# A change to a kernel

A Trainium2 kernel in raw Bass. Each change is traced through the code before it is run; then its result is given, and at the end why.

## The inputs

From the reference program:

~~~python
D_MODEL = 2048
BATCH = 1
SEQ = 256
DEPTH = 1
MIX_DIM = D_MODEL
RWKV_HEAD = 64
RWKV_DIM = MIX_DIM // 2
RWKV_HEADS = RWKV_DIM // RWKV_HEAD
RWKV_DECAY_LORA = max(32, int(round(1.8 * RWKV_DIM ** 0.5 / 32)) * 32)
RWKV_AAA_LORA = max(32, int(round(1.8 * RWKV_DIM ** 0.5 / 32)) * 32)
RWKV_MV_LORA = max(32, int(round(0.6 * RWKV_DIM ** 0.5 / 32)) * 32)
RWKV_GATE_LORA = max(32, int(round(0.6 * RWKV_DIM ** 0.8 / 32)) * 32)
RWKV_GN_EPS = RWKV_HEAD * 1e-5
RWKV_L2_EPS = 1e-12
GDN_HEAD = 128
GDN_V_DIM = MIX_DIM - RWKV_DIM
GDN_V_HEADS = GDN_V_DIM // GDN_HEAD
GDN_QK_HEADS = GDN_V_HEADS // 2
GDN_QK_DIM = GDN_QK_HEADS * GDN_HEAD
GDN_CONV = 4
GDN_CHUNK = 64
GDN_L2_EPS = 1e-6
GDN_NORM_EPS = 1e-6
D_FF = -(-8 * D_MODEL // (3 * 256)) * 256
NORM_EPS = 1e-5
N_RWKV_IN = 3 * RWKV_DIM + RWKV_DECAY_LORA + RWKV_AAA_LORA + RWKV_GATE_LORA
N_GDN_IN = 2 * GDN_QK_DIM + 2 * GDN_V_DIM + 2 * GDN_V_HEADS
N_IN = N_RWKV_IN + N_GDN_IN
N_MIXERS = 4
EPS = 1e-6
def setup_inputs(seed=0):
    out = dict(first_inputs(seed))
    for name, value in second_inputs(seed + 1).items():
        if name != "x":
            out[name + "_2"] = value
    return out
def setup_inputs(seed=0):
    import zlib
    import numpy as np
    out = dict(_drawn_inputs(seed))
    spreads = {}
    factors = {'rwkv_w_up': 25.684,
     'rwkv_a0': 2.918,
     'rwkv_k_k': 12.072,
     'rwkv_r_k': 2.847,
     'rwkv_ln_b': 5.388,
     'ffn_conv_b_2': 8.0}
    for name, (base, spread) in spreads.items():
        noise = np.random.default_rng([zlib.crc32(name.encode()), seed]).standard_normal(out[name].shape)
        drawn = base * np.exp(spread * noise) if base else spread * noise
        out[name] = __import__('jax').numpy.asarray(drawn.astype(out[name].dtype))
    for name, factor in factors.items():
        out[name] = (out[name] * factor).astype(out[name].dtype)
    return out
~~~

## The kernel

This version passes the check below. Parts that the changes do not touch are left out, as marked.

~~~python
from contextlib import ExitStack
import concourse.bass as bass
from concourse import mybir
F32 = mybir.dt.float32
F32R = mybir.dt.float32r
ALU = mybir.AluOpType
ACT = mybir.ActivationFunctionType
AX_X = mybir.AxisListType.X
P = 128
T = 256
D = 2048
KT = D // P
# ... lines 13 to 15 left out
NT = T // P
UNIT = 2048
RAW_SLOTS, HI_SLOTS = 4, 2
GROUP = 8
UG = KT // 2
# ... lines 21 to 23 left out
A_HEADS = 16
# ... lines 25 to 46 left out
COL, _c = {}, 0
for _pack in PACKS:
    for _name, _rows in _pack:
        COL[_name] = _c
        _c += _rows
VEC_COLS = _c
def build(nc, io, out):
    with ExitStack() as ctx:
        sems, counts = {}, {}
        def S(name):
            if name not in sems:
                sems[name] = ctx.enter_context(nc.semaphore(name))
            return sems[name]
        def tick(ins, name, by=1):
            ins.then_inc(S(name), by)
            counts[name] = counts.get(name, 0) + by
            return counts[name]
        def waiter(engine):
            seen = {}
            def got(name, by=1):
                seen[name] = seen.get(name, 0) + by
                engine.wait_ge(S(name), seen[name])
# ... lines 69 to 71 left out
        def at(name, shape, offset, dt=F32):
            return nc.alloc_sbuf_tensor_at(name, shape, dt, offset=offset)
# ... lines 74 to 81 left out
        ident = at("ident", [P, P], o); o += 512
        ones = at("ones", [P, P], o); o += 512
        headones = at("headones", [P, P], o); o += 512
        vec = at("vec", [P, VEC_COLS], o); o += (VEC_COLS * 4 + 63) // 64 * 64
        small = at("small", [P, 256], o); o += 1024
# ... lines 87 to 89 left out
        H = at("H", [P, 2, KT, T], h0, F32R); o += 32768
        r2 = o
# ... lines 92 to 98 left out
        assert r2 + 102192 <= masks and r2 + 90112 + 16600 <= end, (r2, masks, end)
        XIN = at("XIN", [P, NT, D], r2)
        VPACK = at("VPACK", [P, len(PACKS), P], r2 + 16384)
        NSQ = at("NSQ", [P, KT, T], r2)
        NSQ_H = at("NSQ_H", [P, KT, T], h0)
        PR = at("PR", [P, NTILES, TP], r2)
        a3 = r2 + 53056
# ... lines 106 to 122 left out
        R1 = at("R1", [P, PAIRS, P], r2 + T_R * TP * 4 + 16)
        UU = at("UU", [P, PAIRS, P], r2 + T_R * TP * 4 + 16 + 4096)
        LBR = at("LBR", [P, 16, 2, P], h0)
        LKR = at("LKR", [P, 16, 2, P], h0 + 16384)
        TT = at("TT", [P, 16, P], w0)
        TM = at("TM", [P, 16, P], w0 + 8192)
        PM = at("PM", [P, 16, P], w0 + 16384)
        LO = at("LO", [P, 16, P], w0 + 24576)
# ... lines 131 to 137 stand in the diff
        CV = at("CV", [P, 4, T], w0 + 45056)
        QC, KC, VC = QKVC[:, 0:4, :], QKVC[:, 4:8, :], QKVC[:, 8:16, :]
        QG = at("QG", [P, 8, T], a3 + 16384)
        KBE = at("KBE", [P, 16, P], a3 + 24576)
        KG = at("KG", [P, 16, P], a3 + 32768)
        U0 = at("U0", [P, 16, P], a3 + 40960)
        OG = at("OG", [P, 8, T], a3)
        WT = at("WT", [P, 16, P], a3 + 8192)
        GAM = at("GAM", [P, 16, P], r2)
        AT = at("AT", [P, 16, P], r2 + 8192)
        VB = at("VB", [P, 16, P], r2 + 16384)
# ... lines 149 to 157 left out
        COLS = at("COLS", [P, NT, P], h0 + 24576)
        GSQ = at("GSQ", [P, 8, T], a3 + 24576)
        HID = at("HID", [P, 2, FT, T], r2, F32R)
        f0 = r2 + 2 * FT * T * 4
        SG = at("SG", [P, 4, T], f0)
        HS = at("HS", [P, 4, T], f0 + 4096)
        UC = at("UC", [P, 8, T + 2], f0)
        YG = at("YG", [P, 4, T], f0 + 8256)
        YV = at("YV", [P, 4, T], f0 + 12352)
        assert f0 + 16448 <= end
# ... lines 168 to 178 stand in the diff
        ps = [ctx.enter_context(nc.psum_tensor(f"ps{i}", [P, 512], F32)) for i in range(8)]
        w_in, w_out = io["w_in"][0], io["w_out"][0]
        fox = io["fox_w_in_2"][0]
        wup2 = io["ffn_w_up_2"][0]
        U_MISC1, U_IN = 0, 4
        U_OUT = U_IN + 6 * UG
        U_FFN1 = U_OUT + 2 * UG
        U_DOWN1 = U_FFN1 + 11 * UG
        U_MISC2 = U_DOWN1 + FT
        U_FOX = U_MISC2 + 4
        U_OUT2 = U_FOX + 6 * UG
# ... lines 190 to 197 left out
        N_FOX = N_MISC2 + 8
        N_OUT2 = N_FOX + 48
        N_FFN2 = N_OUT2 + 16
# ... lines 201 to 206 left out
        bank_freed = S("bank_freed")
        tile_summed = S("tile_summed")
        FREE_UNITS, FREE_BANKS = RAW_SLOTS, 8
        def rows(w, k, c0, n):
            return w[k * P:(k + 1) * P, c0:c0 + n]
        def unit_cols(u):
            return 1536 if u < U_IN else 512 if U_MISC2 <= u < U_FOX else UNIT
# ... lines 214 to 216 left out
        def _(sp):
# ... lines 218 to 244 left out
            for n in range(NT):
                sp.dma_start(XIN[:, n, :], io["x"][0, n * P:(n + 1) * P, :]).then_inc(S(f"x_landed_{n}"), 16)
            sp.wait_ge(S("vpack_zeroed"), 1)
# ... lines 248 to 280 left out
            for part, c0 in ((0, 0), (1, N_RWKV)):
                stream(U_IN + part * 3 * UG, 3, lambda g, j, c0=c0: [
                    w_in[(2 * j + i) * P:(2 * j + i + 1) * P, bass.ds(g * 1024 + c0, 1024)] for i in range(2)])
# ... lines 284 to 296 left out
            stream_gate_up(U_FFN1, gate_up(io["ffn_w_gate"][0], io["ffn_w_up"][0], 0))
            stream_down(U_DOWN1, io["ffn_w_down"][0])
# ... lines 299 to 303 left out
            stream(U_FOX, 6, lambda g, j: [
                fox[(2 * j + i) * P:(2 * j + i + 1) * P, bass.ds(g * 1024, 1024)] for i in range(2)])
            fox_out = io["fox_w_out_2"][0]
# ... lines 307 to 309 left out
            stream_down(U_DOWN2, io["ffn_w_down_2"][0])
            for n in range(NT):
                for q in range(4):
                    sp.wait_ge(S(f"y_tokens_{n}"), q + 1)
                    sp.dma_start(out[0, n * P:(n + 1) * P, q * 512:(q + 1) * 512],
                                 OUTT[:, n, q * 512:(q + 1) * 512]).then_inc(S("y_stored"), 16)
            sp.wait_ge(S("y_stored"), 16 * 4 * NT)
        @block.gpsimd
        def _(pool):
            def sel(dst, pattern, base, mult, op=ALU.is_ge, fill=0.0):
# ... lines 320 to 325 stand in the diff
                ins = nc.gpsimd.memset(v[:, :, 288:384], 0.0)
            ins.then_inc(S("misc_zeroed"), 1)
            tick(nc.gpsimd.memset(ident[:], 0.0), "pool_step")
            tick(nc.gpsimd.memset(ones[:], 1.0), "pool_step")
            own(pool, "pool_step")
            nc.gpsimd.affine_select(out=ident[:], in_=ident[:], compare_op=ALU.not_equal, fill=1.0, base=0,
                                    pattern=[[-1, P]], channel_multiplier=1).then_inc(S("ident_made"), 1)
            for i, m in enumerate((2, 4, 8, 16, 32, 64)):
                tick(nc.gpsimd.memset(off[:, i, :], 1.0), "pool_step")
            tick(nc.gpsimd.memset(upper, 1.0), "pool_step")
            tick(nc.gpsimd.memset(upper_eq, 1.0), "pool_step")
            tick(nc.gpsimd.memset(lower1[:], 1.0), "pool_step")
            tick(nc.gpsimd.memset(chunk_go[:], 1.0), "pool_step")
            own(pool, "pool_step")
            tick(nc.gpsimd.memset(chunk_go[:].rearrange("p (c t) -> p c t", t=C)[:, :, 0:1], 0.0), "pool_step")
            for i, m in enumerate((2, 4, 8, 16, 32, 64)):
# ... lines 342 to 346 left out
            tick(nc.gpsimd.memset(small[:, 80:144], 0.0), "pool_step")
            tick(nc.gpsimd.memset(causal[:], 0.0), "pool_step")
            own(pool, "pool_step")
            tick(nc.gpsimd.memset(small[:, 95:96], 1.0), "pool_step")
            own(pool, "pool_step")
            tick(nc.gpsimd.memset(small[0:64, 126:127], 1.0), "pool_step")
            own(pool, "pool_step")
            tick(nc.gpsimd.memset(small[64:128, 127:128], 1.0), "pool_step")
            own(pool, "pool_step")
            sel(causal[:], [[-1, P]], 0, 1, fill=-1e30)
            pool.sem_inc(S("masks_made"), 1)
# ... lines 358 to 362 left out
            tick(nc.gpsimd.tensor_tensor(AR[:, :, 1, :], PR[:, T_R:T_R + PAIRS, PAD:TP], EG[:], ALU.mult), "pool_step")
            own(pool, "pool_step")
            tick(nc.gpsimd.memset(R1[:], 0.0), "pool_step")
            tick(nc.gpsimd.memset(UU[:], 0.0), "pool_step")
            own(pool, "pool_step")
            pool.sem_inc(S("r_hat_made"), 1)
# ... lines 369 to 377 left out
                    tick(nc.gpsimd.tensor_tensor(TT[:, s4, :], lt, each(off[:, 0, :]), ALU.mult), "pool_step")
                    tick(nc.gpsimd.tensor_tensor(LO[:, s4, :], lt, each(off[:, 1, :]), ALU.mult), "pool_step")
# ... lines 380 to 385 left out
                    tick(nc.gpsimd.tensor_tensor(sq[:, 0:n, :], sq[:, 0:n, :], sq[:, n:2 * n, :], ALU.add), "pool_step")
# ... lines 387 to 390 left out
        def _(act):
            A = nc.scalar.activation
            def hi(u_const, g=None, step=0):
                lv = 32 * (u_const // 4 + 1)
                uv = u_const - HI_SLOTS + 1 + FREE_UNITS
                if g is not None:
                    lv = g * (8 * step) + lv
                    uv = g * step + uv
                if g is None and u_const < 4:
                    act.wait_ge(landed[u_const], 48)
                else:
                    act.wait_ge(landed[u_const % 4], lv + 16)
                act.wait_ge(unit_used, uv)
                n = unit_cols(u_const)
                A(HIW[:, u_const % 2, 0:n], RAW[:, u_const % 4, 0:n], ACT.Copy).then_inc(hi_made, 1)
# ... lines 406 to 412 left out
            def group_phase(u0, groups, evac=None, n0=0):
                def rest(g):
                    for j in range(2, UG):
                        hi(u0 + j, g, UG)
                    hi(u0 + UG, g, UG)
                    if evac:
                        evac(g)
                    hi(u0 + UG + 1, g, UG)
                with act.Fori(0, groups) as g:
                    rest(g)
            def squares(n0, half, dst=None):
                for f in range(8 * half, 8 * half + 8):
                    act.wait_ge(bank_freed, n0 + f + 1 + FREE_BANKS)
                    A((dst or NSQ)[:, f, :], X[:, f, :], ACT.Square).then_inc(S("squared"), 1)
            def root(k):
                act.wait_ge(S("variance"), k + 1)
                A(rstd[:], rstd[:], ACT.Sqrt).then_inc(S("rooted"), 1)
            def high_parts(k):
                for e in range(8):
                    act.wait_ge(S("h_full"), 8 * HN[k] + e + 1)
                    A(H[:, 0, 2 * e:2 * e + 2, :], NSQ[:, 2 * e:2 * e + 2, :], ACT.Copy).then_inc(S("h_hi"), 1)
            def out_phase(u0, n0, k):
                for g in range(2):
                    u = u0 + g * UG
                    for j in range(2, UG + 1):
                        hi(u + j)
                    squares(n0, g)
                    if g == 1:
                        root(k)
                    hi(u + UG + 1)
                high_parts(k)
            got = waiter(act)
            for dst, src in ((WA_UP[0:64, :], io["rwkv_w_up"][0]), (WA_UP[64:128, :], io["rwkv_a_up"][0]),
# ... lines 446 to 453 stand in the diff
                A(X[:, 4 * q:4 * q + 4, 0:P], ps[q][:, :].rearrange("p (f t) -> p f t", f=4), ACT.Copy)\
                    .then_inc(S("x_tiles"), 1)
            hi(0)
            hi(1)
            act.wait_ge(S("x_tiles"), 8)
            for q in range(4):
                A(NSQ[:, 4 * q:4 * q + 4, :], X[:, 4 * q:4 * q + 4, :], ACT.Square).then_inc(S("squared"), 4)
            root(0)
            high_parts(0)
            hi(2)
            hi(3)
            hi(4)
            hi(5)
            group_phase(U_IN, 3)
            for g in (3, 4, 5):
                for j in range(2, UG + 2 if g < 5 else UG):
                    hi(U_IN + g * UG + j)
# ... lines 471 to 475 left out
                    if (g, j) == (5, 4):
                        got("kq_made")
                        A(KSQ[:], KQ[:], ACT.Square).then_inc(S("hr_sq"), 1)
            def head_root():
                got("hr_var")
                A(rstd[0:16], rstd[0:16], ACT.Sqrt).then_inc(S("hr_root"), 1)
            for name, dst, bias in (("w_lora", EG, "rwkv_w0"), ("a_lora", BH, "rwkv_a0")):
                for t in range(PAIRS):
# ... lines 484 to 486 left out
                    c = COL[bias] + t
                    ins = A(dst[:, t, :], ps[b][:, (t % 2) * T:(t % 2 + 1) * T], ACT.Sigmoid, bias=vec[:, c:c + 1])
                ins.then_inc(S(f"{name}_sigmoid"), 1)
            head_root()
            got("decay_summed")
            A(EG[:], GS[:], ACT.Exp, scale=-DECAY_RATE).then_inc(S("decay_exp"), 1)
            A(ENG[:], GS[:], ACT.Exp, scale=DECAY_RATE).then_inc(S("decay_exp"), 1)
            def heads4(b):
                return ps[b][:, :].rearrange("p (h t) -> p h t", h=4)
            def inversion(PM, beside=None):
                for lev in range(1, 6):
                    for b in range(4):
                        got("inv_p")
                        A(PM[:, 4 * b:4 * b + 4, :], heads4(2 * b), ACT.Copy).then_inc(S("inv_pm"), 1)
# ... lines 501 to 516 left out
            for n in range(NT):
                for i, dst in enumerate((VTOK, BTOK, KTOK)):
                    for hb in range(2):
                        got("tok_turned")
                        A(dst[:, 4 * hb:4 * hb + 4, :], heads4(2 * i + hb), ACT.Copy).then_inc(S("tok_made"), 1)
# ... lines 522 to 535 left out
            A(RN[:], BH[:], ACT.Square).then_inc(S("hr_sq"), 1)
# ... lines 537 to 539 left out
            A(GSQ[:], QKVC[:, 0:8, :], ACT.Square).then_inc(S("hr_sq"), 1)
            A(H[:, 0, 0:PAIRS, :], BH[:], ACT.Copy).then_inc(S("mix_hi"), 1)
# ... lines 542 to 544 left out
            A(a_log, a_log, ACT.Exp).then_inc(S("a_exp"), 1)
            got("softplus_abs")
            A(RWK[32:40, 1, :], RWK[32:40, 1, :], ACT.Exp, scale=-1.0).then_inc(S("softplus_exp"), 1)
            got("softplus_plus1")
            A(RWK[32:40, 1, :], RWK[32:40, 1, :], ACT.Ln).then_inc(S("softplus_ln"), 1)
# ... lines 550 to 552 left out
            A(k_left, COLS[:, :, 96:104], ACT.Exp).then_inc(S("cols_exp"), 1)
# ... lines 554 to 558 left out
            for n in range(NT):
                n8 = slice(8 * n, 8 * n + 8)
                got("gam_diff")
                A(GAM[:, n8, :], GAM[:, n8, :], ACT.Exp).then_inc(S("gam_exp"), 1)
# ... lines 563 to 574 left out
            for b in range(4):
                got("u0_summed")
                A(U0[:, 4 * b:4 * b + 4, :], heads4(b), ACT.Copy).then_inc(S("u0_out"), 1)
            for c in range(NCH):
                for hb in range(2):
                    got("o_summed")
                    A(OG[:, 4 * hb:4 * hb + 4, c * C:(c + 1) * C],
                      ps[4 + hb][:, 0:256].rearrange("p (h t) -> p h t", h=4), ACT.Copy).then_inc(S("o_out"), 1)
            got("o_out", 2 * NCH)
            A(GSQ[:], OG[:], ACT.Square).then_inc(S("hr_sq"), 1)
            head_root()
            got("yb_full")
            A(H[:, 0, PAIRS:KT, :], OG[:], ACT.Copy).then_inc(S("mix_hi"), 1)
            def ffn_phase(u0, evac, tail):
                for j in range(2, UG):
                    hi(u0 + j)
                with act.Fori(0, 10) as g:
                    hi(u0 + UG, g, UG)
                    evac(g)
                    for j in range(1, UG):
                        hi(u0 + UG + j, g, UG)
                        tail(g, j)
                hi(u0 + 11 * UG)
                evac(10)
                hi(u0 + 11 * UG + 1)
                for j in range(1, UG):
                    tail(10, j)
            def down(u0, n0=None, last=False):
                for half in range(2):
                    b = u0 + half * (FT // 2)
                    with act.Fori(0, 5) as i:
                        for j in range(4):
                            hi(b + 2 + j, i, 4)
                    if last and half:
                        return
                    hi(b + 22)
# ... lines 611 to 614 left out
                    hi(b + 23)
# ... lines 616 to 619 left out
            def tail_ffn1(g, j):
                if j == 1:
                    act.wait_ge(bank_freed, g * 8 + (N_FFN1 + 8 + FREE_BANKS))
                    A(HID[:, 0, bass.ds(g * 4, 4), :], HS[:], ACT.Copy).then_inc(S("hid_hi"), 1)
            hi(U_OUT)
            hi(U_OUT + 1)
            out_phase(U_OUT, N_OUT, 1)
            ffn_phase(U_FFN1, evac_ffn1, tail_ffn1)
            down(U_DOWN1, N_DOWN1)
            for f in range(KT):
                act.wait_ge(S("x_scaled"), f + 1)
                A(NSQ[:, f, :], X[:, f, :], ACT.Square).then_inc(S("squared"), 1)
            root(3)
            high_parts(3)
            hi(U_MISC2 + 2)
# ... lines 635 to 662 stand in the diff
                    if i < GROUP - 1:
                        act.wait_ge(tile_summed, g * 7 + (M_FFN2 + i + 1))
                    else:
                        act.wait_ge(unit_used, g * UG + (U_FFN2 + UG + FREE_UNITS))
                    if i == 0:
                        act.wait_ge(S("hid_made"), g + 12)
                    A(UC[:, i, 2:2 + T], ps[i][:, 0:T], ACT.Copy).then_inc(bank_freed, 1)
            def tail_ffn2(g, j):
# ... lines 671 to 673 left out
                elif j == 5:
                    act.wait_ge(S("hid_full"), g + 1)
                    A(HID[:, 0, bass.ds(g * 4, 4), :], YV[:], ACT.Copy).then_inc(S("hid_hi"), 1)
            ffn_phase(U_FFN2, evac_ffn2, tail_ffn2)
            down(U_DOWN2, last=True)
            for q in range(4):
                got("turned_a")
                A(OUTT[:, 0, q * 512:(q + 1) * 512], ps[q][:, :], ACT.Copy).then_inc(S("y_tokens_0"), 1)
        @block.vector
        def _(dve):
            V = nc.vector
            def step(ins):
                tick(ins, "dve_step")
            def settle():
                own(dve, "dve_step")
            def lo(u_const, g=None, stepu=0):
                v = u_const + 1
                dve.wait_ge(hi_made, v if g is None else g * stepu + v)
                n = unit_cols(u_const)
                V.tensor_tensor(LOW[:, u_const % 4, 0:n], RAW[:, u_const % 4, 0:n],
                                HIW[:, u_const % 2, 0:n].bitcast(F32), ALU.subtract).then_inc(lo_made, 1)
# ... lines 695 to 701 left out
            def group_phase(u0, groups, evac):
                with dve.Fori(0, groups) as g:
                    for j in range(2, UG):
                        lo(u0 + j, g, UG)
                    lo(u0 + UG, g, UG)
                    evac(g)
                    lo(u0 + UG + 1, g, UG)
# ... lines 709 to 735 left out
            c0 = 0
# ... lines 737 to 755 left out
            dve.sem_inc(bank_freed, FREE_BANKS)
# ... lines 757 to 764 left out
            for f in range(3):
                summed(0, f, U_IN, nf=3)
                V.tensor_copy(PR[:, f, PAD:TP], ps[f][:, 0:T]).then_inc(bank_freed, 6 if f == 2 else 1)
            lo(5)
            def evac_in(g):
                for f in range(GROUP):
                    summed(2, f, U_IN + UG, g)
                    V.tensor_copy(PR[:, bass.ds(g * 8 + (3 + f), 1), PAD:TP], ps[f][:, 0:T])\
                        .then_inc(bank_freed, 1)
# ... lines 774 to 799 left out
            dve.wait_ge(bank_freed, N_IN + 24 + FREE_BANKS)
# ... lines 801 to 813 left out
            def head_rsqrt(scale, eps, meanwhile=None):
                got("hr_sum")
                V.tensor_scalar(rstd[0:16], ps[0][0:16, 0:T], scale, eps, ALU.mult, ALU.add).then_inc(S("hr_var"), 1)
                if meanwhile:
                    meanwhile()
                got("hr_root")
                V.reciprocal(rstd[0:16], rstd[0:16]).then_inc(S("hr_inv"), 1)
            def pair_of(b):
                return ps[b][:, :].rearrange("p (a t) -> p a t", a=2)
# ... lines 823 to 864 left out
            dve.sem_inc(S("hats_made"), 1)
# ... lines 866 to 954 left out
            dve.sem_inc(S("y_normed"), 1)
            for t in range(PAIRS):
                cw, cb = COL["rwkv_ln_w"] + t, COL["rwkv_ln_b"] + t
# ... lines 958 to 971 left out
            dve.sem_inc(S("rows_zeroed"), 1)
# ... lines 973 to 980 left out
            dve.sem_inc(S("softplus_abs"), 1)
            step(V.tensor_scalar(RWK[g32, 0, :], RWK[g32, 0, :], 0.0, None, ALU.max))
            got("softplus_exp")
            V.tensor_scalar(RWK[g32, 1, :], RWK[g32, 1, :], 1.0, None, ALU.add).then_inc(S("softplus_plus1"), 1)
# ... lines 985 to 993 left out
            V.tensor_tensor(ROWS[96:104, :].rearrange("p (c j) -> p c j", j=C),
                            gc[:, :, C - 1:C].broadcast_to([8, NCH, C]), gc, ALU.subtract).then_inc(S("rows_made"), 1)
# ... lines 996 to 999 left out
            for q in range(4):
                got("hr_bc")
                s2 = QKVC[:, 2 * q:2 * q + 2, :]
# ... lines 1003 to 1008 left out
            V.tensor_copy(COLS[:], ps[4][:, 0:T].rearrange("p (n t) -> p n t", n=NT)).then_inc(S("cols_made"), 1)
# ... lines 1010 to 1036 left out
            for n in range(NT):
# ... lines 1038 to 1050 left out
                V.tensor_tensor(gTT[:, n8, :], gTT[:, n8, :], many(ident[:], 8), ALU.add).then_inc(S("gtt_start"), 1)
# ... lines 1052 to 1079 left out
            for q in range(4):
                got("hr_bc")
                s2 = slice(2 * q, 2 * q + 2)
# ... lines 1083 to 1090 left out
            def residual(m0, u_end, half):
                for f in range(GROUP):
                    summed(m0, f, u_end)
                    x = X[:, half * 8 + f, :]
                    V.tensor_tensor(x, x, ps[f][:, 0:T], ALU.add).then_inc(bank_freed, 1)
            def out_phase(u0, n0, m0, norm_args):
# ... lines 1097 to 1103 left out
                dve.wait_ge(bank_freed, n0 + 16 + FREE_BANKS)
# ... lines 1105 to 1119 left out
            dve.sem_inc(S("hid_made"), 1)
            def ffn_phase(u0, evac, tail):
                for j in range(2, UG):
                    lo(u0 + j)
                with dve.Fori(0, 10) as g:
                    lo(u0 + UG, g, UG)
                    evac(g)
                    for j in range(1, UG):
                        lo(u0 + UG + j, g, UG)
                        tail(g, j)
                lo(u0 + 11 * UG)
                evac(10)
                lo(u0 + 11 * UG + 1)
                for j in range(1, UG):
                    tail(10, j)
            def evac_ffn1(g):
                for i in range(4):
# ... lines 1137 to 1140 left out
                    V.tensor_tensor(HS[:, i, :], SG[:, i, :], ps[2 * i + 1][:, 0:T], ALU.mult).then_inc(bank_freed, 2)
# ... lines 1142 to 1149 left out
            dve.wait_ge(bank_freed, N_MISC2 + FREE_BANKS)
            inverse_root(2, 1e-5)
            c = COL["final_norm_w"]
            for f in range(KT):
                V.scalar_tensor_tensor(X[:, f, :], X[:, f, :], vec[:, c + f:c + f + 1], rstd[:], ALU.mult, ALU.mult)\
                    .then_inc(S("x_scaled"), 1)
            lo(U_MISC2 + 1)
            dve.wait_ge(S("x_scaled"), KT)
            norm(3, "mix_norm_2", 1e-6)
            lo(U_MISC2 + 2)
            lo(U_MISC2 + 3)
            lo(U_FOX)
            dve.wait_ge(unit_used, U_FOX + FREE_UNITS)
            V.tensor_copy(FM[:], ps[0][:, 0:T]).then_inc(bank_freed, 8)
            lo(U_FOX + 1)
            def evac_fox(g):
# ... lines 1166 to 1221 stand in the diff
                    src = CB[:, h, blk:blk + w // P, :].rearrange("p b t -> p (b t)")
                    step(V.scalar_tensor_tensor(SC[:, z, c0:c0 + w], src, FQ[:, n, h:h + 1], ps[z][:, c0:c0 + w],
                                                ALU.subtract, ALU.add))
                settle()
# ... lines 1226 to 1231 stand in the diff
                for n, c0, w in ((0, 0, P), (1, P, T)):
                    ins = V.tensor_scalar(SC[:, z, c0:c0 + w], SC[:, z, c0:c0 + w], AST[:, z, 4 + n:5 + n], None,
                                          ALU.mult)
                ins.then_inc(S("prob_normed"), 1)
            def out_lo(h):
# ... lines 1237 to 1247 stand in the diff
            def y(i):
                return (YG, YV)[i % 2][:, i // 2, :]
            def tap(g, k, i):
                c = COL[f"conv{k}"] + (i % 2) * FT + i // 2
                return vec[:, bass.ds(g * 4 + c, 1)]
            def evac_ffn2(g):
                cb = COL["ffn_conv_b_2"]
                for i in range(GROUP):
                    dve.wait_ge(bank_freed, g * 8 + (N_FFN2 + i + 1 + FREE_BANKS))
                    if i == 0:
                        dve.wait_ge(S("hid_made"), g + 12)
                    ins = V.tensor_scalar(y(i), UC[:, i, 0:T], tap(g, 0, i),
                                          vec[:, bass.ds(g * 4 + (cb + (i % 2) * FT + i // 2), 1)], ALU.mult, ALU.add)
                ins.then_inc(S("conv_step"), 1)
            def tail_ffn2(g, j):
                if j in (1, 2):
                    dve.wait_ge(S("conv_step"), g * 3 + j)
                    for i in range(GROUP):
                        ins = V.scalar_tensor_tensor(y(i), UC[:, i, j:j + T], tap(g, j, i), y(i), ALU.mult, ALU.add)
# ... lines 1267 to 1277 left out
            for q in range(4):
                got("turned_v")
                V.tensor_copy(OUTT[:, 1, q * 512:(q + 1) * 512], ps[4 + q][:, :]).then_inc(S("y_tokens_1"), 1)
        @block.tensor
        def _(pe):
            mm = nc.tensor.matmul
            def h_in(part, k):
                return H[:, part, k, :]
            def unit(u, tiles, nf, wcol, first=False, last=False, g=None, step=0, n0=None, hcol=h_in, h_wait=None):
                v = u + 1
                pe.wait_ge(lo_made, v if g is None else g * step + v)
                for kk, k in enumerate(tiles):
                    if h_wait is not None and kk == 0:
                        pe.wait_ge(*h_wait)
                    for f in range(nf):
                        if first and kk == 0:
                            bv = n0 + f + 1 - 8 + FREE_BANKS
                            pe.wait_ge(bank_freed, bv if g is None else g * 8 + bv)
# ... lines 1296 to 1311 left out
            def group_phase(u0, n0, groups, wcol=plain, k_norm=None):
                with pe.Fori(0, groups) as g:
                    for j in range(UG):
                        hw = None if k_norm is None else (S("h_made"), 8 * HN[k_norm] + j + 1)
                        unit(u0 + j, [2 * j, 2 * j + 1], GROUP, wcol, j == 0, j == UG - 1, g, UG, n0, h_wait=hw)
            def down(u0, n0, made0):
                for half in range(2):
                    b = u0 + half * (FT // 2)
                    for j in range(2):
                        unit(b + j, [2 * j, 2 * j + 1], GROUP, plain, j == 0, n0=n0 + 8 * half,
                             hcol=lambda part, k: HID[:, part, k, :], h_wait=(S("hid_made"), made0 + 10))
# ... lines 1323 to 1326 left out
                    for j in range(18, 22):
                        unit(b + j, [2 * j, 2 * j + 1], GROUP, plain, last=j == 21,
                             hcol=lambda part, k: HID[:, part, k, :], h_wait=(S("hid_made"), made0 + 11))
# ... lines 1330 to 1339 left out
            pe.sem_inc(unit_used, FREE_UNITS)
# ... lines 1341 to 1351 left out
            for i, pack in enumerate(PACKS):
# ... lines 1353 to 1355 left out
                nc.tensor.transpose(ps[i % 4][:, (i // 4) * P:(i // 4) * P + r], VPACK[0:r, i, :],
                                    ident[0:r, 0:r]).then_inc(S("vecs_turned"), 1)
# ... lines 1358 to 1366 left out
            for name, r, b0 in (("w_lora", slice(0, 64), 0), ("a_lora", slice(64, 128), 4)):
                for t in range(PAIRS):
                    pe.wait_ge(bank_freed, N_OUT - 8 + b0 + t // 2 + 1 + FREE_BANKS)
# ... lines 1370 to 1373 left out
            def head_rsqrt(src, tiles, sel, width):
                got("hr_sq")
                for f in range(tiles):
                    ins = mm(ps[0][0:16, 0:T], sel[:, 15 - f * width - (width - 1):31 - f * width - (width - 1)],
                             src[:, f, :], start=f == 0, stop=f == tiles - 1)
                ins.then_inc(S("hr_sum"), 1)
                got("hr_inv")
                for f in range(tiles):
                    n = P // width
                    for e in range(width):
                        h = f * width + e
                        ins = mm(ps[f // 2][e * n:(e + 1) * n, (f % 2) * T:(f % 2 + 1) * T],
                                 ident[0:16, h:h + 1].broadcast_to([16, n]), rstd[0:16], start=True, stop=True)
                    if f % 2:
                        ins.then_inc(S("hr_bc"), 1)
# ... lines 1389 to 1578 left out
            for c in range(NCH):
                n, r = c // 2, slice(C * (c % 2), C * (c % 2) + C)
                cc = slice(c * C, c * C + C)
# ... lines 1582 to 1605 left out
            pe.sem_inc(S("weights_place_free"), 1)
            head_rsqrt(GSQ, 8, sel1, 1)
            got("mix_made", 2)
            group_phase(U_OUT, N_OUT, 2)
            norm(1)
            group_phase(U_FFN1, N_FFN1, 11, gate_up_col, 1)
            down(U_DOWN1, N_DOWN1, 1)
            norm(2)
            norm(3, presummed=False)
            for j in range(4):
# ... lines 1616 to 1656 stand in the diff
                v0, v1 = (VT[:, n, h * P:(h + 1) * P] for n in range(NT))
                mm(ps[4 + z][:, 0:P], v0, PT[:, z, 0:P], start=True, stop=True)
# ... lines 1659 to 1669 stand in the diff
            group_phase(U_FFN2, N_FFN2, 11, gate_up_col, 4)
            down(U_DOWN2, N_DOWN2, 12)
            pe.wait_ge(bank_freed, N_END + FREE_BANKS)
            for n in range(NT):
                for q in range(4):
                    for i in range(4):
                        ins = nc.tensor.transpose(ps[4 * n + q][:, i * P:(i + 1) * P],
                                                  X[:, 4 * q + i, n * P:(n + 1) * P], ident[:])
                    ins.then_inc(S("turned_v" if n else "turned_a"), 1)
def kernel(**inputs):
# ... lines 1680 to 1683 left out
    arrays, io = {}, {}
    for name in NAMES:
        a = np.ascontiguousarray(inputs[name])
        arrays[f"in_{name}"] = a
        io[name] = nc.dram_tensor(f"in_{name}", a.shape, mybir.dt.from_np(a.dtype), kind="ExternalInput").ap()
    out = nc.dram_tensor("out_y", (1, T, D), F32, kind="ExternalOutput").ap()
    build(nc, io, out)
    return run_bass_kernel_spmd(nc, [arrays], core_ids=[0]).results[0]["out_y"]
~~~

## The check

Each version is built for the chip and then run in the instruction-level simulator with its race detector on. The run must end, and the outputs must be finite and agree with the reference within bounds. A version can fail by a data race, a semaphore race, a deadlock, NaN or inf, wrong values, a read of memory that it has not written, or a refusal by the build. The simulator fills memory that was never written with NaN and refuses most reads of bytes that still belong to an earlier tile. The race detector takes semaphore waits and drains, with what follows from them, as order. Queue order serves between TensorE's matmuls and transposes, except in the row-tile case below; on another engine it does not order a compute instruction's write after an earlier compute instruction's read, whatever the distance. It also counts as data races, when nothing orders them, two engines on one PSUM bank and 32-partition quadrant, reads included; two matmuls from different row tiles of one tiling mode into one bank and quadrant; and two Pool instructions in which different Q7 cores both read or both write the same 16 partitions, the cores being counted from each operand's start partition. A wait on an engine's compute instruction covers its earlier compute instructions. Most reads of SBUF or PSUM bytes last written under another tensor's name are refused, padding included.

## Change 1, to the kernel above

~~~diff
--- before.py
+++ after.py
@@ -131,7 +131,7 @@
         KTOK = at("KTOK", [P, PAIRS, P], w0 + 32768)
         ST = at("ST", [P, 2, PAIRS, P], w0 + 36864)
         rdecay, gdecay = small[:, 0:32], small[:, 32:64]
-        a_log, dt_bias, fox_bias = small[32:40, 64:65], small[32:40, 65:66], small[0:16, 66:67]
+        a_log, dt_bias, fox_bias = small[32:40, 64:65], small[32:40, 65:66], small[96:128, 66:67]
         sel1, sel2 = small[:, 80:111], small[:, 112:142]
         g_exp, k_left, beta_exp = (small[:, c:c + 16].rearrange("p (n h) -> p n h", n=NT) for c in (144, 160, 176))
         QKVC = PR[:, T_GQ:T_GQ + 16, PAD:TP]
@@ -168,11 +168,12 @@
         QKV = at("QKV", [P, 48, T], r2)
         FM = at("FM", [P, T], r2 + 49152)
         VT = at("VT", [P, NT, D], r2 + 50176)
-        ASQ = at("ASQ", [P, 16, T], r2 + 50176)
+        ASQ = at("ASQ", [P, 32, T], r2 + 50176)
         CB = at("CB", [P, A_HEADS, 3, P], r2 + 66560)
         SC = at("SC", [P, 2, 384], r2 + 91136)
         PT = at("PT", [P, 2, 384], r2 + 94208)
         FW = at("FW", [P, 3, T], r2 + 97280)
+        f_in = slice(96, 128)
         AST = at("AST", [P, 2, 8], r2 + 100352)
         FQ = at("FQ", [P, NT, A_HEADS], r2 + 100416)
         OUTT = at("OUTT", [P, NT, D], r2)
@@ -320,6 +321,7 @@
                 tick(nc.gpsimd.affine_select(out=dst, in_=dst, compare_op=op, fill=fill, base=base,
                                              pattern=pattern, channel_multiplier=mult), "pool_step")
                 own(pool, "pool_step")
+            tick(nc.gpsimd.memset(small[:, 66:67], 0.0), "pool_step")
             nc.gpsimd.memset(VPACK[:], 0.0).then_inc(S("vpack_zeroed"), 1)
             for j in range(4):
                 v = RAW[:, j, 0:1536].rearrange("p (k n) -> p k n", k=4)
@@ -446,8 +448,9 @@
                              (G_UP[:, 0, :], io["rwkv_g_up"][0, 0:P, :]),
                              (G_UP[0:32, 1, :], io["rwkv_g_up"][0, P:160, :])):
                 act.dma_start(dst, src).then_inc(S("loras_landed"), 16)
+            act.wait_ge(S("vpack_zeroed"), 1)
             for dst, src in ((a_log, io["gdn_A_log"][0]), (dt_bias, io["gdn_dt_bias"][0]),
-                             (fox_bias, io["fox_b_f_2"][0])):
+                             (fox_bias[16:32], io["fox_b_f_2"][0])):
                 act.dma_start(dst, src.rearrange("(h a) -> h a", a=1)).then_inc(S("smalls_landed"), 16)
             for q in range(4):
                 act.wait_ge(S("x_turned"), q + 1)
@@ -635,28 +638,43 @@
             hi(U_MISC2 + 3)
             hi(U_FOX)
             hi(U_FOX + 1)
-            group_phase(U_FOX, 6)
-            for part in range(2):
-                got("att_in")
-                A(ASQ[:], QKV[:, 16 * part:16 * part + 16, :], ACT.Square).then_inc(S("hr_sq"), 1)
-                head_root()
-            got("softplus_abs")
-            A(FW[0:16, 1, :], FW[0:16, 1, :], ACT.Exp, scale=-1.0).then_inc(S("softplus_exp"), 1)
-            got("softplus_plus1")
-            A(FW[0:16, 1, :], FW[0:16, 1, :], ACT.Ln).then_inc(S("softplus_ln"), 1)
-            for b in range(0, 8, 2):
+            group_phase(U_FOX, 4)
+            for g in (4, 5):
+                for j in range(2, UG + 2):
+                    hi(U_FOX + g * UG + j)
+                    if (g, j) == (4, 3):
+                        got("softplus_abs")
+                        A(FW[f_in, 1, :], FW[f_in, 1, :], ACT.Exp, scale=-1.0).then_inc(S("softplus_exp"), 1)
+                    if (g, j) == (4, 5):
+                        got("softplus_plus1")
+                        A(FW[f_in, 1, :], FW[f_in, 1, :], ACT.Ln).then_inc(S("softplus_ln"), 1)
+                    if g == 5 and j < UG:
+                        sets = (0, 2, 4, 5, 6, 7, 8)
+                        for q in range(sets[j - 2], sets[j - 1]):
+                            if q == 0:
+                                act.wait_ge(bank_freed, N_FOX + 32 + FREE_BANKS)
+                            ins = A(ASQ[:, 4 * q:4 * q + 4, :], QKV[:, 4 * q:4 * q + 4, :], ACT.Square)
+                            if q == 7:
+                                ins.then_inc(S("hr_sq"), 1)
+            got("hr_var")
+            A(FW[0:16, 0:2, :], FW[0:16, 0:2, :], ACT.Sqrt).then_inc(S("hr_root"), 1)
+            for i in range(8):
                 got("turned_a")
-                A(VT[:, b // 4, (b % 4) * 512:(b % 4 + 1) * 512], ps[b][:, :], ACT.Copy).then_inc(S("vt_made_a"), 1)
-            for h in range(A_HEADS):
+                A(VT[:, i // 4, (i % 4) * 512:(i % 4 + 1) * 512], ps[1 + (8 + i) % 7][:, :], ACT.Copy)\
+                    .then_inc(S("vt_made"), 1)
+            for h in range(A_HEADS + 2):
                 z = h % 2
-                for n, c0, w in ((0, 0, P), (1, P, T)):
-                    got("score_max")
-                    A(SC[:, z, c0:c0 + w], SC[:, z, c0:c0 + w], ACT.Exp, bias=AST[:, z, n:n + 1],
-                      accum_out=AST[:, z, 2 + n:3 + n]).then_inc(S("prob_made"), 1)
-                got("pt_turned")
-                A(PT[:, z, :], ps[2 + z][:, 0:384], ACT.Copy).then_inc(S("pt_made"), 1)
-                got("att_summed")
-                A(H[:, 0, h, :], ps[4 + z][:, 0:T], ACT.Copy).then_inc(S("att_hi"), 1)
+                if h < A_HEADS:
+                    for n, c0, w in ((0, 0, P), (1, P, T)):
+                        got("score_max")
+                        A(SC[:, z, c0:c0 + w], SC[:, z, c0:c0 + w], ACT.Exp, bias=AST[:, z, n:n + 1],
+                          accum_out=AST[:, z, 2 + n:3 + n]).then_inc(S("prob_made"), 1)
+                if 0 < h <= A_HEADS:
+                    got("pt_turned")
+                    A(PT[:, 1 - z, :], ps[3 - z][:, 0:384], ACT.Copy).then_inc(S("pt_made"), 1)
+                if h > 1:
+                    got("att_summed")
+                    A(H[:, 0, h - 2, :], ps[4 + z][:, 0:T], ACT.Copy).then_inc(S("att_hi"), 1)
             out_phase(U_OUT2, N_OUT2, 4)
             def evac_ffn2(g):
                 for i in range(GROUP):
@@ -1166,56 +1184,60 @@
                 for f in range(GROUP):
                     summed(M_FOX, f, U_FOX + UG, g)
                     V.tensor_copy(QKV[:, bass.ds(g * 8 + f, 1), :], ps[f][:, 0:T]).then_inc(bank_freed, 1)
-            group_phase(U_FOX, 6, evac_fox)
-            dve.wait_ge(bank_freed, N_OUT2 + FREE_BANKS)
-            dve.sem_inc(S("att_in"), 1)
-            got("f_rows")
-            f16 = slice(0, 16)
-            step(V.tensor_scalar(FW[f16, 0, :], ps[7][f16, 0:T], fox_bias, -1.0, ALU.add, ALU.mult))
-            settle()
-            step(V.tensor_scalar(FW[f16, 1, :], FW[f16, 0, :], -1.0, None, ALU.mult))
-            settle()
-            step(V.tensor_tensor(FW[f16, 1, :], FW[f16, 1, :], FW[f16, 0, :], ALU.max))
-            step(V.tensor_scalar(FW[f16, 2, :], FW[f16, 0, :], 0.0, None, ALU.max))
-            settle()
-            for part, gain in enumerate(("fox_q_gain_2", "fox_k_gain_2")):
-                c = COL[gain]
-                head_rsqrt(1.0 / P, 1e-6)
-                for q in range(8):
-                    got("hr_bc")
-                    s2 = QKV[:, 16 * part + 2 * q:16 * part + 2 * q + 2, :]
-                    step(V.scalar_tensor_tensor(s2, s2, vec[:, c:c + 1], pair_of(q), ALU.mult, ALU.mult))
-                settle()
-                if part == 0:
-                    step(V.tensor_scalar(QKV[:, 0:16, :], QKV[:, 0:16, :], float(P) ** -0.5, None, ALU.mult))
-                    settle()
-                    dve.sem_inc(S("att_in"), 1)
-                    dve.sem_inc(S("softplus_abs"), 1)
-            dve.sem_inc(S("qk_normed"), 1)
-            got("softplus_exp")
-            V.tensor_scalar(FW[f16, 1, :], FW[f16, 1, :], 1.0, None, ALU.add).then_inc(S("softplus_plus1"), 1)
-            got("softplus_ln")
-            step(V.tensor_tensor(FW[f16, 0, :], FW[f16, 1, :], FW[f16, 2, :], ALU.add))
-            settle()
-            step(V.memset(FW[f16, 1, :], 1.0))
-            settle()
-            V.tensor_tensor_scan(FW[f16, 2, :], FW[f16, 1, :], FW[f16, 0, :], 0.0, ALU.mult, ALU.add)\
-                .then_inc(S("forget_summed"), 1)
-            for b in range(1, 8, 2):
-                got("turned_v")
-                V.tensor_copy(VT[:, b // 4, (b % 4) * 512:(b % 4 + 1) * 512], ps[b][:, :]).then_inc(S("vt_made_v"), 1)
+            group_phase(U_FOX, 4, evac_fox)
+            for g in (4, 5):
+                for j in range(2, UG + 2):
+                    lo(U_FOX + g * UG + j)
+                    if j == UG:
+                        evac_fox(g)
+                    if (g, j) == (4, 2):
+                        step(V.tensor_scalar(FW[f_in, 0, :], FM[f_in, :], fox_bias, -1.0, ALU.add, ALU.mult))
+                        settle()
+                        step(V.tensor_scalar(FW[f_in, 1, :], FW[f_in, 0, :], -1.0, None, ALU.mult))
+                        settle()
+                        V.tensor_tensor(FW[f_in, 1, :], FW[f_in, 1, :], FW[f_in, 0, :], ALU.max)\
+                            .then_inc(S("softplus_abs"), 1)
+                        step(V.tensor_scalar(FW[f_in, 2, :], FW[f_in, 0, :], 0.0, None, ALU.max))
+                    if (g, j) == (4, 4):
+                        got("softplus_exp")
+                        V.tensor_scalar(FW[f_in, 1, :], FW[f_in, 1, :], 1.0, None, ALU.add)\
+                            .then_inc(S("softplus_plus1"), 1)
+                    if (g, j) == (4, 6):
+                        got("softplus_ln")
+                        step(V.tensor_tensor(FW[f_in, 0, :], FW[f_in, 1, :], FW[f_in, 2, :], ALU.add))
+                        settle()
+                        step(V.memset(FW[f_in, 1, :], 1.0))
+                        settle()
+                        V.tensor_tensor_scan(FW[f_in, 2, :], FW[f_in, 1, :], FW[f_in, 0, :], 0.0, ALU.mult, ALU.add)\
+                            .then_inc(S("forget_summed"), 1)
+            got("hr_sum")
+            got("forget_summed")
+            step(V.tensor_scalar(FW[0:16, 0, :], ps[0][0:16, 0:T], P * 1e-6, None, ALU.add))
+            V.tensor_scalar(FW[0:16, 1, :], ps[0][0:16, T:2 * T], 1.0 / P, 1e-6, ALU.mult, ALU.add)\
+                .then_inc(S("hr_var"), 1)
             got("forget_cols")
-            V.tensor_copy(FQ[:], ps[0][:, 0:32].rearrange("p (n h) -> p n h", n=NT)).then_inc(S("forget_cols_out"), 1)
-            for q in range(8):
+            V.tensor_copy(FQ[:], ps[7][:, 0:64].rearrange("p (n h) -> p n h", n=NT)[:, :, 16:32])\
+                .then_inc(S("forget_cols_out"), 1)
+            for i in range(8):
                 got("forget_rows")
-                rows2 = ps[q][:, :].rearrange("p (h n t) -> p h n t", h=2, n=2)
-                cb = CB[:, 2 * q:2 * q + 2, :, :]
+                rows2 = ps[1 + i % 7][:, :].rearrange("p (h n t) -> p h n t", h=2, n=2)
+                cb = CB[:, 2 * i:2 * i + 2, :, :]
                 V.tensor_tensor(cb[:, :, 0, :], rows2[:, :, 0, :], many(causal[:], 2), ALU.add)
                 V.tensor_copy(cb[:, :, 1, :], rows2[:, :, 0, :])
                 V.tensor_tensor(cb[:, :, 2, :], rows2[:, :, 1, :], many(causal[:], 2), ALU.add)\
                     .then_inc(S("bias_made"), 1)
+                if i == 2:
+                    got("hr_root")
+                    V.reciprocal(FW[0:16, 0:2, :], FW[0:16, 0:2, :]).then_inc(S("hr_inv"), 1)
+            for part, gain in enumerate(("fox_q_gain_2", "fox_k_gain_2")):
+                c = COL[gain]
+                for q in range(8):
+                    got("hr_bc")
+                    s2 = QKV[:, 16 * part + 2 * q:16 * part + 2 * q + 2, :]
+                    V.scalar_tensor_tensor(s2, s2, vec[:, c:c + 1], pair_of(q), ALU.mult, ALU.mult)\
+                        .then_inc(S("qk_normed"), 1)
             got("bias_made", 8)
-            def probs(h):
+            def biased(h):
                 z = h % 2
                 got("scores_made")
                 for n, c0, w, blk in ((0, 0, P, 0), (1, P, T, 1)):
@@ -1226,6 +1248,8 @@
                 for n, c0, w in ((0, 0, P), (1, P, T)):
                     V.tensor_reduce(AST[:, z, n:n + 1], SC[:, z, c0:c0 + w], AX_X, ALU.max, negate=True)\
                         .then_inc(S("score_max"), 1)
+            def normalised(h):
+                z = h % 2
                 got("prob_made", 2)
                 step(V.reciprocal(AST[:, z, 4:6], AST[:, z, 2:4]))
                 settle()
@@ -1237,11 +1261,13 @@
                 got("att_hi")
                 V.tensor_tensor(H[:, 1, h, :], ps[4 + h % 2][:, 0:T], H[:, 0, h, :].bitcast(F32), ALU.subtract)\
                     .then_inc(S("att_made"), 1)
-            for h in range(A_HEADS):
-                probs(h)
-                if h:
-                    out_lo(h - 1)
-            out_lo(A_HEADS - 1)
+            for h in range(A_HEADS + 3):
+                if h < A_HEADS:
+                    biased(h)
+                if 0 < h <= A_HEADS:
+                    normalised(h - 1)
+                if h > 2:
+                    out_lo(h - 3)
             out_phase(U_OUT2, N_OUT2, M_OUT2, (4, "ffn_norm_2", 1e-6))
             step(V.memset(UC[:, :, 0:2], 0.0))
             settle()
@@ -1616,41 +1642,58 @@
                 unit(U_MISC2 + j, [4 * j + i for i in range(4)], 1, lambda kk, f: kk * P, j == 0, j == 3,
                      n0=N_MISC2, h_wait=(S("h_made"), 8 * HN[3] + 2 * j + 2))
             group_phase(U_FOX, N_FOX, 6)
-            got("att_in")
-            mm(ps[7][0:16, 0:T], ident[:, 112:128], FM[:], start=True, stop=True).then_inc(S("f_rows"), 1)
-            head_rsqrt(ASQ, 16, sel1, 1)
-            head_rsqrt(ASQ, 16, sel1, 1)
-            got("qk_normed")
-            for b in range(8):
-                for i in range(4):
-                    ins = nc.tensor.transpose(ps[b][:, i * P:(i + 1) * P],
-                                              QKV[:, 32 + (b % 4) * 4 + i, (b // 4) * P:(b // 4 + 1) * P], ident[:])
-                ins.then_inc(S("turned_v" if b % 2 else "turned_a"), 1)
+            got("hr_sq")
+            pe.wait_ge(bank_freed, N_OUT2 + FREE_BANKS)
+            for part in range(2):
+                for h in range(A_HEADS):
+                    ins = mm(ps[0][0:16, part * T:(part + 1) * T], sel1[:, 15 - h:31 - h], ASQ[:, 16 * part + h, :],
+                             start=h == 0, stop=h == A_HEADS - 1)
+            ins.then_inc(S("hr_sum"), 1)
             got("forget_summed")
-            got("vt_made_a", 4)
             for n in range(NT):
-                ins = nc.tensor.transpose(ps[0][:, n * 16:(n + 1) * 16], FW[0:16, 2, n * P:(n + 1) * P],
-                                          ident[0:16, 0:16])
+                ins = nc.tensor.transpose(ps[7][:, n * 32:(n + 1) * 32], FW[f_in, 2, n * P:(n + 1) * P],
+                                          ident[f_in, f_in])
             ins.then_inc(S("forget_cols"), 1)
-            got("vt_made_v", 4)
-            got("forget_cols_out")
-            for h in range(A_HEADS):
-                ins = mm(ps[h // 2][:, (h % 2) * T:(h % 2 + 1) * T], ident[0:16, h:h + 1].broadcast_to([16, P]),
-                         FW[0:16, 2, :], start=True, stop=True)
-                if h % 2:
-                    ins.then_inc(S("forget_rows"), 1)
-            got("bias_made", 8)
+            for i in range(8):
+                if i == 6:
+                    got("forget_cols_out")
+                if i == 7:
+                    got("bias_made")
+                for e in range(2):
+                    r = 112 + 2 * i + e
+                    ins = mm(ps[1 + i % 7][:, e * T:(e + 1) * T], ident[f_in, r:r + 1].broadcast_to([32, P]),
+                             FW[f_in, 2, :], start=True, stop=True)
+                ins.then_inc(S("forget_rows"), 1)
+            for i in range(8):
+                got("bias_made" if i < 7 else "vt_made")
+                for e in range(4):
+                    ins = nc.tensor.transpose(ps[1 + (8 + i) % 7][:, e * P:(e + 1) * P],
+                                              QKV[:, 32 + (i % 4) * 4 + e, (i // 4) * P:(i // 4 + 1) * P], ident[:])
+                ins.then_inc(S("turned_a"), 1)
+            got("hr_inv")
+            got("vt_made", 7)
+            for part in range(2):
+                for h in range(A_HEADS):
+                    if part and h % 2 == 0:
+                        got("qk_normed")
+                    ins = mm(ps[h // 2][:, (h % 2) * T:(h % 2 + 1) * T], ident[0:16, h:h + 1].broadcast_to([16, P]),
+                             FW[0:16, part, :], start=True, stop=True)
+                    if h % 2:
+                        ins.then_inc(S("hr_bc"), 1)
+            got("qk_normed", 8)
             def scores(h):
                 z = h % 2
                 mm(ps[z][:, 0:P], QKV[:, h, 0:P], QKV[:, 16 + h, 0:P], start=True, stop=True)
                 mm(ps[z][:, P:3 * P], QKV[:, h, P:T], QKV[:, 16 + h, :], start=True, stop=True)\
                     .then_inc(S("scores_made"), 1)
-            def mix(h):
+            def turn(h):
                 z = h % 2
                 got("prob_normed")
                 for i in range(3):
                     ins = nc.tensor.transpose(ps[2 + z][:, i * P:(i + 1) * P], SC[:, z, i * P:(i + 1) * P], ident[:])
                 ins.then_inc(S("pt_turned"), 1)
+            def mix(h):
+                z = h % 2
                 got("pt_made")
                 if h >= 2:
                     got("att_made")
@@ -1659,11 +1702,13 @@
                 mm(ps[4 + z][:, P:T], v0, PT[:, z, P:2 * P], start=True, stop=False)
                 mm(ps[4 + z][:, P:T], v1, PT[:, z, 2 * P:3 * P], start=False, stop=True)\
                     .then_inc(S("att_summed"), 1)
-            for h in range(A_HEADS):
-                scores(h)
-                if h:
-                    mix(h - 1)
-            mix(A_HEADS - 1)
+            for h in range(A_HEADS + 2):
+                if h < A_HEADS:
+                    scores(h)
+                if 0 < h <= A_HEADS:
+                    turn(h - 1)
+                if h > 1:
+                    mix(h - 2)
             got("att_made", 2)
             group_phase(U_OUT2, N_OUT2, 2)
             norm(4)
~~~

### Trace

1. Hunks in order.
- `fox_bias` moves to `small[96:128, 66:67]`.
- `ASQ` grows to [P,32,T] at r2+50176; `f_in = 96:128`.
- Pool: new `memset(small[:, 66:67])` ahead of the `VPACK` memset.
- ACT: waits `vpack_zeroed`; the bias DMA goes to partitions 112..127.
- ACT fox phase: groups 4, 5 unrolled, with Exp/Ln on `FW[f_in]` and squares into `ASQ`; Sqrt on `FW[0:16,0:2]`; all 8 `VT` copies from `ps[1+(8+i)%7]`; skewed head loop.
- DVE: softplus reads `FM[f_in]`; variances from ps[0]; `FQ` from ps[7]; `CB` from `ps[1+i%7]`; `probs` split into `biased` and `normalised`.
- PE: sums into ps[0], transposes into ps[7], row broadcasts, V transposes, rsqrt broadcasts; `mix` split into `turn` and `mix`.

2. Space. `ASQ` ends at r2+50176+32768 = r2+82944, over `VT` (to 66560) and part of `CB` (66560..91136), below `SC`. `CB` is written after `got("forget_rows")`, whose matmuls follow the `ASQ` sums on PE; `VT` after `turned_a`, later still. The squares finish (`hr_sq`) before either, so the overlap is ordered.

3. Bias column. `vpack_zeroed` is raised by a later Pool instruction, and a wait covers earlier ones, so the DMA follows the memset. The two memsets touch different bytes. DVE reads 96..127, all written under `small`. The wait on `smalls_landed` is in lines left out.

4. Softplus chain. `FM` is written by DVE with `then_inc(bank_freed, 8)`; the read in (4,2) has no printed direct wait. PE's group 0 waits `bank_freed >= N_FOX+f+1`, which for f=7 is N_MISC2+16, the value reached by the `FM` copy (8 initial + N_MISC2 + 8). DVE then waits `summed` on those matmuls, so the write is ordered transitively.
Does `FW[f_in,2]` written in (4,2) reach its read in (4,6) without a `settle()`? The add in (4,4) raises `softplus_plus1`, ACT waits, raises `softplus_ln`, DVE waits: covered. The (4,4) add rewrites `FW[.,1]` after `softplus_exp`, which follows `softplus_abs`. The scan follows two `settle()` calls. All operands start at partition 96, so no quadrant mismatch.

5. Squares. `sets` gives j=2: q 0,1; j=3: 2,3; j=4: 4; j=5: 5; j=6: 6; j=7: 7. The wait N_FOX+32+8 is met when evac of groups 0..3 has finished, i.e. `QKV[0:32]`. `hr_sq` gets one increment and PE one `got`.

6. PE sums. Two groups share ps[0], columns 0:256 and 256:512, but run one after the other; the second `start` clears bits only, and the first group is complete. `bank_freed >= N_OUT2+8` covers all 48 evacuations.

7. ps[0] reads and ps[7]. DVE reads ps[0] after `hr_sum`. PE's transposes into ps[7] use row tile 96; input [32,128] gives [128,32] per n, columns 0:64; `[:, :, 16:32]` selects partitions 112..127, as the old `ident[:,112:128]` did. Partition 96 is a start position that the Trainium skill, TensorE page, lists for tiles. DVE and PE each `got("forget_summed")` once against one increment. `FW[0:16]` and `FW[96:128]` are disjoint.

8. Bank rotation. Row broadcasts i=0..7 use banks 1,2,3,4,5,6,7,1. i=6 waits `forget_cols_out`; i=7 waits `bias_made` 1. V transposes use 2,3,4,5,6,7,1,2: i=0 waits `bias_made` 2 (bank 2 read at DVE i=1); i=5 waits 7 (bank 7); i=6 waits 8 (bank 1, DVE i=7); i=7 waits `vt_made` 1 (bank 2 copied). PE total is 8 against 8 increments. The rsqrt broadcasts (row tile 0) wait `vt_made` 8 and `hr_inv`, which follows the ps[0] reads through `hr_var`, `hr_root`. Different row tiles on one bank are thus always separated by a wait. DVE reaches `got("hr_root")` at i=2 with ACT's Sqrt depending only on `hr_var`: no cycle.

9. Normalising. Part 1, h=2q waits `qk_normed` q+1 before rewriting bank q; final count 16 of 16. `hr_bc` 16 against 16. Can `hr_bc` run ahead ambiguously? One engine increments it in order. The q scale: 1/sqrt(s+P·eps) = P^-0.5/sqrt(s/P+eps), equal to the removed multiply.

10. Head loop orders.
PE: scores0; scores1, turn0; scores2, turn1, mix0; ...
DVE: biased0; biased1, norm0; biased2, norm1; biased3, norm2, out_lo0; ...
ACT: exp0; exp1, ptcopy0; exp2, ptcopy1, atthi0; ...
Deadlock? mix(h) for h≥2 waits out_lo(h-2), at DVE trip h+1, needing scores(h+1) (PE trip h+1, before mix(h) in trip h+2) and norm(h), needing exp(h); atthi(h-2) needs mix(h-2). Last trips: DVE h=16 norm15, out_lo13; 17, 18 finish. PE's `att_made` total 14+2 = 16. No cycle.

11. `ps[z]` reuse. scores2 follows turn0's wait `prob_normed` 1; norm0 follows biased0's PSUM reads, so bank 0 is free. turn(h) into `ps[2+z]`: turn2 (trip 3) needs ptcopy0 done; mix0 in trip 2 waited `pt_made` 1. ptcopy2 over `PT[:,0]` follows turn2, after mix0. ptcopy uses `ps[3-z]`, `PT[1-z]`, matching head h-1.

12. `SC[:, z]` reuse. biased2 writes `SC[:,0]` after `got("scores_made")` 3. turn0 reads `SC[:,0]`. PE issues scores1, turn0 in trip 1 and scores2 in trip 2, so the increment from scores2 covers turn0's transposes. Trip 15: scores15 follows turn13 of trip 14. ACT's exp0 access is covered by norm0's `prob_made` wait on DVE. norm0's own write of `SC[:,0]` precedes `prob_normed`, which PE waited before scores2.

13. `AST`. biased2 writes `AST[0,0:2]`, read by exp0, covered by `prob_made` 2. exp2 writes `AST[0,2:4]`, read by norm0's reciprocal; exp2 waits `score_max` from biased2, a later DVE instruction. norm2 writes `AST[0,4:6]` after norm0's reads: norm2 waits `prob_made` 6, after `score_max`, covering them.
Two engines on one bank? atthi(h) reads `ps[4+z]`, out_lo(h) follows `att_hi`; mix(h+2) follows `att_made`.

14. Same-engine neighbours. The two variance ops write different slots of `FW[0:16]`; last earlier accessors lie long before. `FQ` is written by DVE and read in biased0: `forget_cols_out` gates PE i=6, whose `forget_rows` DVE waits. The first `step` before `hr_var` is covered by `hr_var`. The reciprocal follows `hr_root`. `H[:,0,h-2]` writes follow PE's fox reads. The final `got("turned_a")` counts continue at 8 on ACT with 8 increments; `turned_v` now starts from 0 on both sides.
In ACT's unrolled groups `hi(u)` with g None: u = U_FOX+8g+j gives lv = 32(u//4+1), equal to the looped `g*64 + lv` as 8/4·32 = 64. `summed` with an integer g is defined in lines left out.

15. Weighing. No certain fault appears. The riskiest new accesses are the bank reuse across row tiles, closed by `got("bias_made" ...)` and `got("vt_made", 7)`, and the `SC` rewrite, closed by `got("scores_made")`. Residual risk lies in builder acceptance of the partition-96 transpose. The version is expected to pass.

Verdict before the run: it passes the check (chance of passing: 66 in 100).

### Result

The version passed the check.

## Why change 1 passed

A near version failed with a data race:

~~~text
RaceCondition: Serialization hazard (Pool instruction with Q7 core 0 writing SBUF partitions 96-111 then Pool instruction with Q7 core 6 writing SBUF partitions 96-111): the earlier instruction is Pool instruction #5 and engine Pool is only synchronized with Pool instructions through #4 when the current instruction issues; two Q7 cores both reading, or both writing, the same 16 SBUF partitions at the same time can corrupt data and hang the Pool engine (seen on trn2 hardware). Make the Pool engine wait for the earlier instruction's completion before it issues the current one.
Earlier instruction:
[cut]
~~~

From that version to this one:

~~~diff
--- before.py
+++ after.py
@@ -322,5 +322,5 @@
                                              pattern=pattern, channel_multiplier=mult), "pool_step")
                 own(pool, "pool_step")
-            nc.gpsimd.memset(fox_bias, 0.0)
+            tick(nc.gpsimd.memset(small[:, 66:67], 0.0), "pool_step")
             nc.gpsimd.memset(VPACK[:], 0.0).then_inc(S("vpack_zeroed"), 1)
             for j in range(4):
@@ -650,5 +650,6 @@
                         A(FW[f_in, 1, :], FW[f_in, 1, :], ACT.Ln).then_inc(S("softplus_ln"), 1)
                     if g == 5 and j < UG:
-                        for q in range({2: 0, 3: 2, 4: 4, 5: 5, 6: 6, 7: 7}[j], {2: 2, 3: 4, 4: 5, 5: 6, 6: 7, 7: 8}[j]):
+                        sets = (0, 2, 4, 5, 6, 7, 8)
+                        for q in range(sets[j - 2], sets[j - 1]):
                             if q == 0:
                                 act.wait_ge(bank_freed, N_FOX + 32 + FREE_BANKS)
~~~

The weakest place is the new Pool memset, issued directly before `nc.gpsimd.memset(VPACK[:], 0.0)` with no wait between them. The deciding rule comes from the check and the message: two unordered Pool instructions race when different Q7 cores write the same 16 partitions, with cores counted from each operand's start partition. The bytes need not overlap.

The near version had `nc.gpsimd.memset(fox_bias, 0.0)` on `small[96:128, 66:67]`. That operand starts at 96, so core 0 gets partitions 96-111. An operand starting at 0 gives 96-111 to core 6 (6·16 = 96). The message is cut before it names the instructions, so the pair is likely this memset and the `VPACK` memset.

The passing line clears `small[:, 66:67]` from partition 0, so both memsets give each 16-partition group to the same core. That shared start protects the `VPACK` memset. The added `tick` only increments `pool_step` and puts no wait between the two. `vpack_zeroed` then orders the bias DMA after both.

The message says corruption and hangs were seen on trn2. Neither version's behaviour on the chip is shown: not run.

The trace in hindsight. The outcome was reached with the wrong reason at the deciding place. Step 3 cleared the Pool pair because the memsets "touch different bytes", which held equally in the failing version. The common start at partition 0 is what closes it, and step 15 did not rank this risk.

Steps 8 to 13 carried the rest, and their banks and counts recount correctly (`bias_made` 8, `qk_normed` 16, `att_made` 14+2). Steps 3 (`smalls_landed`), 4 and 14 (`summed`; `turned_v` starting at 0) rested on left-out lines. Step 14's "long before" is distance, not a wait. The result settles that the build accepts the partition-96 transpose and that the detector finds these accesses ordered.

To carry over. When a Pool instruction is added beside another with no wait between them, compare the start partitions of their operands as well as their bytes. If the starts differ and the partition ranges overlap, the check counts different Q7 cores writing the same 16 partitions as a race.
